# A change to a kernel

A Trainium2 kernel in Tile. Each change is traced through the code before it is run; then its result is given, and at the end why.

## The inputs

From the reference program:

~~~python
D_MODEL = 1024
BATCH = 1
SEQ = 256
DEPTH = 2
N_RET_HEADS = 4
RET_QK_DIM = D_MODEL // N_RET_HEADS
RET_V_DIM = 2 * RET_QK_DIM
RET_QK_TOTAL = N_RET_HEADS * RET_QK_DIM
RET_V_TOTAL = N_RET_HEADS * RET_V_DIM
RET_IN_WIDTH = 2 * RET_QK_TOTAL + 2 * RET_V_TOTAL
RET_CHUNK = 128
ROPE_BASE = 10000.0
POOL_WINDOWS = (2, 4, 8, 16)
POOL_GROUPS = len(POOL_WINDOWS)
POOL_GROUP_WIDTH = D_MODEL // POOL_GROUPS
D_FF = ((8 * D_MODEL // 3 + 255) // 256) * 256
N_EXPERTS = 8
TOP_K = 2
D_FF_EXPERT = 7 * D_MODEL // 2
MOE_BLOCK = 256
N_MOD = 6
EPS = 1e-6
N_A = (DEPTH + 1) // 2
N_B = DEPTH // 2
kernel_name = 'hybrid_retention_pool_moe_adaln'
_drawn_inputs = setup_inputs
def setup_inputs(seed: int = 0) -> dict:
    key = jax.random.key(seed)
    ks = jax.random.split(key, 24)
    f32 = jnp.float32
    nrm = lambda k, shape, s: jax.random.normal(k, shape, f32) * s
    D = D_MODEL
    return {
        'x': nrm(ks[0], (BATCH, SEQ, D), 1.0),
        'c': nrm(ks[1], (BATCH, D), 1.0),
        'ada_w': nrm(ks[2], (DEPTH, D, N_MOD * D), 0.5 * D ** -0.5),
        'ada_b': nrm(ks[3], (DEPTH, N_MOD * D), 0.01),
        'norm_gain': 1.0 + nrm(ks[4], (DEPTH, 2, D), 0.05),
        'ret_w_in': nrm(ks[5], (N_A, D, RET_IN_WIDTH), D ** -0.5),
        'ret_gn_gain': 1.0 + nrm(ks[6], (N_A, RET_V_TOTAL), 0.05),
        'ret_w_out': nrm(ks[7], (N_A, RET_V_TOTAL, D), RET_V_TOTAL ** -0.5),
        'ffn_w_gate': nrm(ks[8], (N_A, D, D_FF), D ** -0.5),
        'ffn_w_up': nrm(ks[9], (N_A, D, D_FF), D ** -0.5),
        'ffn_w_down': nrm(ks[10], (N_A, D_FF, D), D_FF ** -0.5),
        'pool_w': nrm(ks[11], (N_B, POOL_GROUPS, POOL_GROUP_WIDTH, POOL_GROUP_WIDTH), POOL_GROUP_WIDTH ** -0.5),
        'pool_b': nrm(ks[12], (N_B, POOL_GROUPS, POOL_GROUP_WIDTH), 0.01),
        'pool_scale': 1.0 + nrm(ks[13], (N_B, D), 0.1),
        'moe_router': nrm(ks[14], (N_B, D, N_EXPERTS), D ** -0.5),
        'moe_w_gate': nrm(ks[15], (N_B, N_EXPERTS, D, D_FF_EXPERT), D ** -0.5),
        'moe_w_up': nrm(ks[16], (N_B, N_EXPERTS, D, D_FF_EXPERT), D ** -0.5),
        'moe_w_down': nrm(ks[17], (N_B, N_EXPERTS, D_FF_EXPERT, D), D_FF_EXPERT ** -0.5),
        'final_norm_gain': 1.0 + nrm(ks[18], (D,), 0.05),
    }
def setup_inputs(seed=0):
    import zlib
    import numpy as np
    out = dict(_drawn_inputs(seed))
    spreads = {}
    factors = {'ada_b': 3.062, 'ret_gn_gain': 5.315, 'pool_b': 23.048, 'pool_scale': 2.676}
    for name, (base, spread) in spreads.items():
        noise = np.random.default_rng([zlib.crc32(name.encode()), seed]).standard_normal(out[name].shape)
        drawn = base * np.exp(spread * noise) if base else spread * noise
        out[name] = __import__('jax').numpy.asarray(drawn.astype(out[name].dtype))
    for name, factor in factors.items():
        out[name] = (out[name] * factor).astype(out[name].dtype)
    return out
~~~

## The kernel

This version passes the check below. Parts that the changes do not touch are left out, as marked.

~~~python
import math
from collections import deque
from contextlib import ExitStack, contextmanager, nullcontext
import concourse.bass as bass
import concourse.tile as tile
from concourse import mybir
from concourse.bass import ds
from concourse._compat import with_exitstack
F = mybir.dt.float32
R = mybir.dt.float32r
I32 = mybir.dt.int32
AF = mybir.ActivationFunctionType
# ... lines 13 to 15 left out
SP = mybir.EngineType.SP
P = 128
D = 1024
KD = D // P
T = 256
TB = T // P
EPS = 1e-6
NH = 4
DV = 512
DFF = 2816
NFB = DFF // 256
NE = 8
DFE = 3584
NJ = DFE // 512
WINDOWS = (2, 4, 8, 16)
C_GAIN, C_ADAB, C_PB, C_PS, C_FG, C_GN, C_RT = 0, 32, 128, 136, 144, 152, 168
N_COLS = C_RT + 64
K_ID, K_TRI, K_IOTA, K_LOW, K_DM = 0, 128, 256, 384, 448
K_CS = K_DM + NH * 384
K_BAND = K_CS + 2 * TB * P
N_CONST = K_BAND + 4 * 384
W_FIRST = (8, 4, 0, 2)
W_REST = (5, 9, 1, 3, 6, 10, 7, 11)
N_RAW, N_SPL, N_E8, N_OHT = 6, 3, 4, 4
HALF = P // 2
N_WIDE = 3
WIDE = tuple(0 < p <= N_WIDE for p in range(NE))
_wide = iter([(p, j) for p in range(1, N_WIDE + 1) for j in range(NJ)])
# ... lines 44 to 51 stand in the diff
    nc = tc.nc
    cst = ctx.enter_context(tc.tile_pool(name="cst", bufs=1))
    act = ctx.enter_context(tc.tile_pool(name="act", bufs=1))
    sm = ctx.enter_context(tc.tile_pool(name="sm", bufs=3))
    psA = ctx.enter_context(tc.tile_pool(name="psA", bufs=6, space=PSUM))
    psT = ctx.enter_context(tc.tile_pool(name="psT", bufs=2, space=PSUM))
    def bank():
        return psA.tile([P, 512], F, tag="a", name="bank")
    def tbank():
        return psT.tile([P, 512], F, tag="t", name="tbank")
    def buf(tag, shape, bufs=1, dt=F, name=None):
        return act.tile([P] + shape, dt, tag=tag, name=name or tag, bufs=bufs)
    def w2(shape, name, dt=F):
        return buf("w2", shape, 4, dt, name)
    c1 = act.tile([1, D], F, tag="g_row", name="c1", bufs=1)
    nc.sync.dma_start(c1, c_row)
    xs = cst.tile([P, TB, D], F, name="xs")
    for b in range(TB):
        nc.sync.dma_start(xs[:, b], x[b * P:(b + 1) * P, :])
    kp = cst.tile([P, K_DM], F, name="kp")
    ident = kp[:, K_ID:K_ID + P]
    col = cst.tile([P, N_COLS], F, name="col")
    nc.sync.dma_start(ident, const[:, K_ID:K_ID + P])
    ada_first = act.tile([P, 2048], F, tag="raw", name="raw", bufs=N_RAW)
    nc.sync.dma_start(ada_first, ada_0[0])
    nc.sync.dma_start(col, cols)
# ... lines 78 to 81 left out
    nc.vector.tensor_add(fold, ident[:, 0:HALF], ident[:, HALF:P])
    cb = buf("cb", [2048])[:, :D]
    silu_c = nc.scalar.activation(c1, c1, AF.Silu)
    for h in range(2):
        ps = tbank()
        nc.tensor.matmul(ps, one[0:1].to_broadcast([1, P]), c1[:, 512 * h:512 * (h + 1)], start=True, stop=True)
        nc.vector.tensor_copy(cb[:, 512 * h:512 * (h + 1)], ps)
    def split(hi, lo, src):
        return nc.scalar.activation(hi, src, AF.Copy), nc.vector.tensor_sub(lo, src, hi.bitcast(F))
    @contextmanager
    def behind(*instructions):
        with ExitStack() as s:
            for i in instructions:
# ... lines 95 to 100 stand in the diff
            ring.append((tag, bufs, uses - 1))
        t = buf(tag, [2048], bufs, name="raw")
        n = 1024 if in_halves else 2048
        for c in range(0, 2048, n):
            nc.sync.dma_start(t[:, c:c + n], src[:, c:c + n])
        return t
    def weights(src, step=2048, held=((), (), (), ()), in_halves=False):
# ... lines 108 to 115 stand in the diff
                    splits.append(split(hi[:, strip], lo[:, strip], t[:, strip]))
            parts.append((hi, lo))
        def at(c, n=512):
            hi, lo = parts[c // 2048]
            return hi[:, c % 2048:c % 2048 + n], lo[:, c % 2048:c % 2048 + n]
        at.splits = splits
        return at
    def mm3(ps, xh, xl, wh, wl, start, stop):
        nc.tensor.matmul(ps, xh, wh, start=start, stop=False)
        nc.tensor.matmul(ps, xh, wl, start=False, stop=False)
        nc.tensor.matmul(ps, xl, wh, start=False, stop=stop)
    mod = cst.tile([P, 96], F, name="mod")
    def ada_sums(src, ms, w=None):
        if w is None:
            w = load(src)
        for s, m in zip((w[:, :D], w[:, D:]), ms):
            nc.vector.scalar_tensor_tensor(s, s, 1.0, cb, op0=ALU.mult, op1=ALU.mult, accum_out=mod[:, m:m + 1])
    ada_done = 0
    def ada_next(n):
        nonlocal ada_done
        for _ in range(n):
            if ada_done < 40:
# ... lines 138 to 140 left out
                if m % 8 == 6:
                    s = slice(m - 6, m + 2)
                    nc.vector.tensor_add(mod[:, s], mod[:, s], col[:, C_ADAB + m - 6:C_ADAB + m + 2])
    def mcol(l, m):
        return mod[:, 48 * l + 8 * m:48 * l + 8 * m + 8]
    def row_to(ps, cols4):
        for i in range(4):
            nc.tensor.transpose(ps[:, i * P:(i + 1) * P], cols4[:, i:i + 1].to_broadcast([P, P]), ident)
    def row(r, cols8, bank_of=None):
        for h in range(0, KD, 4):
            ps = (bank_of or tbank)()
            row_to(ps, cols8[:, h:h + 4])
            nc.scalar.activation(r[:, h * P:(h + 4) * P], ps, AF.Copy)
        return r
    def gain_of(l, i):
        c = C_GAIN + (2 * l + i) * KD
        return col[:, c:c + KD]
    def acol(l, s, gain):
        a = cst.tile([P, KD], F, name=f"acol{l}{s}")
        nc.vector.scalar_tensor_tensor(a, mcol(l, s + 1), 1.0, gain, op0=ALU.add, op1=ALU.mult)
        return a
    def rstd_of(ss, scale, n=1):
        v = sm.tile([P, n], F, tag="var", name="var")
        nc.vector.tensor_scalar(v, ss, scale, EPS, op0=ALU.mult, op1=ALU.add)
        s = sm.tile([P, n], F, tag="sd", name="sd")
        root = nc.scalar.activation(s, v, AF.Sqrt)
# ... lines 167 to 169 left out
    def norm_scale(b, junk):
        ss = sm.tile([P, 2], F, tag="ss", name="ss")
        v = sm.tile([P, 1], F, tag="var", name="var")
        for n in range(2):
            c = slice(512 * n, 512 * (n + 1))
            nc.scalar.activation(junk(n), xs[:, b, c], AF.Square, scale=D ** -0.5, accum_out=ss[:, n:n + 1])
            if n == 0:
                nc.vector.tensor_scalar(v, ss[:, 0:1], EPS, None, op0=ALU.add)
        s = sm.tile([P, 1], F, tag="sd", name="sd")
        root = nc.scalar.activation(s, ss[:, 1:2], AF.Sqrt, bias=v)
# ... lines 180 to 182 left out
    def table(func, after):
        t = sm.tile([P, 1], F, tag="tab", name="tab")
        nc.scalar.activation(t, after, func, scale=0.0)
    def normed(xn, b):
        rs, root = norm_scale(b, lambda n: xn[:, b, 512 * n:512 * (n + 1)])
        return root, nc.vector.tensor_scalar_mul(xn[:, b], xs[:, b], rs), rs
    def hT_parts():
        return buf("T_h", [KD, T], dt=R), buf("T_l", [KD, T], dt=R)
    def mod_f(vector, out, ps, a, s, k):
        if vector:
            nc.vector.tensor_scalar(out, ps, a[:, k:k + 1], s[:, k:k + 1], op0=ALU.mult, op1=ALU.add)
        else:
            nc.scalar.activation(out, ps, AF.Identity, scale=a[:, k:k + 1], bias=s[:, k:k + 1])
    def mod_T(hi, lo, ps, a, s, k, vector=False):
        t = w2([ps.shape[1]], "hT_f")
        mod_f(vector, t, ps, a, s, k)
        return split(hi, lo, t)
    def transpose4(src):
        ps = tbank()
        for i in range(4):
            nc.tensor.transpose(ps[:, i * P:(i + 1) * P], src[:, i * P:(i + 1) * P], ident)
        return ps
    def tok(b):
        return slice(b * P, (b + 1) * P)
    with behind(silu_c):
        table(AF.Sqrt, one)
    xn = buf("a8", [TB, D], 2, name="xn")
# ... lines 210 to 213 left out
    xT = buf("e8", [KD, T], N_E8, name="xT")
    for b in range(TB):
        for g in range(0, KD, 4):
            ps = transpose4(xn[:, b, g * P:(g + 4) * P])
            nc.scalar.activation(xT[:, g:g + 4, tok(b)], ps.rearrange("p (c t) -> p c t", c=4), AF.Copy)
    scale1 = cst.tile([P, KD], F, name="scale1")
    nc.vector.tensor_scalar(scale1, col[:, C_ADAB + 8:C_ADAB + 16], 1.0, None, op0=ALU.add)
    first = [[tbank() for _ in range(TB)]] + [[bank() for _ in range(TB)] for _ in range(3)]
    for k in range(KD):
        ada_sums(ada_0[k], (k, 8 + k), None if k else ada_first)
        nc.scalar.activation(mod[:, k:k + 1], mod[:, k:k + 1], AF.Identity, bias=col[:, C_ADAB + k:C_ADAB + k + 1])
        nc.vector.scalar_tensor_tensor(a1[:, k:k + 1], mod[:, 8 + k:9 + k], scale1[:, k:k + 1], gain_of(0, 0)[:, k:k + 1],
                                       op0=ALU.add, op1=ALU.mult)
        h_k = mod_T(hh[:, k], hl[:, k], xT[:, k], a1, mod, k)
        at = weights(w_0[k], 1024, held=((), h_k))
        for f in range(4):
            wh, wl = at(512 * f)
            for b in range(TB):
                mm3(first[f][b], hh[:, k, tok(b)], hl[:, k, tok(b)], wh, wl, k == 0, k == KD - 1)
    kd = buf("kd", [K_BAND - K_DM])
    nc.sync.dma_start(kd, const[:, K_DM:K_BAND])
    nc.sync.dma_start(kp[:, P:K_DM], const[:, P:K_DM])
    def rotary(pss):
        for b in range(TB):
            c0 = K_CS - K_DM + 2 * P * b
            cs = kd[:, c0:c0 + 2 * P].rearrange("p (s o d) -> p s o d", s=2, o=1)
            psv = pss[b].rearrange("p (a d) -> p a d", d=P)
            pc = w2([2, 2, P], "rot_c")
            qs = w2([2, 2, P], "rot_s")
            for d, i in ((pc, 0), (qs, 1)):
                nc.vector.tensor_mul(d.rearrange("p h s d -> p (h s) d"), psv, cs[:, i].to_broadcast([P, 4, P]))
            o = w2([2, 2, P], "rot_o")
# ... lines 246 to 248 left out
            yield b, ps.rearrange("p (c t) -> p c t", c=4)
    def win_done(f, pss, st):
        if f < 4:
            if f < 2:
                st["qk"] = buf("qk", [2, 4, T])
            d = st["qk"][:, f // 2]
            for b, ps in rotary(pss):
                nc.scalar.activation(d[:, :, tok(b)], ps, AF.Copy)
        else:
            h = f % 4
            if f"vy{h}" not in st:
                st[f"vy{h}"] = buf("a8", [2, TB, DV], 2)
            for b in range(TB):
                if f < 8:
                    nc.scalar.activation(st[f"vy{h}"][:, 0, b], pss[b], AF.Copy)
                else:
                    nc.scalar.activation(st[f"vy{h}"][:, 1, b], pss[b], AF.Silu)
    def scores(h, st):
        ps = tbank()
        i0 = 2 * (h % 2)
        q, k = st["qk"][:, 0], st["qk"][:, 1]
        for i in (i0, i0 + 1):
            nc.tensor.matmul(ps[:, 0:256], k[:, i, 0:P], q[:, i, :], start=(i == i0), stop=(i > i0))
        for i in (i0, i0 + 1):
            nc.tensor.matmul(ps[:, 256:384], k[:, i, P:T], q[:, i, P:T], start=(i == i0), stop=(i > i0))
        s = st[f"s{h}"] = buf("dT", [384], 2, name="sT")
        nc.vector.tensor_mul(s, ps[:, 0:384], kd[:, 384 * h:384 * (h + 1)])
    def attend(h, st):
# ... lines 277 to 290 left out
        rs, _ = rstd_of(mv[:, :, 1], 1.0, TB)
        for b in range(TB):
            nc.scalar.activation(y[:, b], y[:, b], AF.Copy, scale=rs[:, b:b + 1])
            ps = transpose4(y[:, b])
            for i in range(4):
                gain = col[:, C_GN + 4 * h + i:C_GN + 4 * h + i + 1]
                p1, hi = ps[:, i * P:(i + 1) * P], yT[:, 0, i, tok(b)]
# ... lines 298 to 305 left out
    st = {}
# ... lines 307 to 310 left out
    after = {0: [(attend, 0)], 2: [(attend, 1)], 4: [(scores, 2), (scores, 3)], 6: [(attend, 2)], 7: [(attend, 3)]}
    for i, f in enumerate(W_REST):
        at = weights(w_in[i])
# ... lines 314 to 324 left out
    for h in range(NH):
        yT = st[f"yT{h}"]
        at = weights(w_out[h])
        last = h == NH - 1
        steps = [(i, b) for i in range(4) for b in range(TB)]
        if last:
            steps = [(i, b) for b in range(TB) for i in range(4)]
# ... lines 332 to 342 left out
    for b in range(TB):
        root, scaled, _ = normed(xn, b)
# ... lines 345 to 349 left out
        else:
            with behind(root):
                table(AF.Silu, xs[:, b, 0:1])
        for g in range(0, KD, 4):
            ps = transpose4(xn[:, b, g * P:(g + 4) * P])
            for i in range(4):
                k = g + i
                h_done = mod_T(hh[:, k, tok(b)], hl[:, k, tok(b)], ps[:, i * P:(i + 1) * P], a, mcol(0, 3), k, i % 2)
    acc = [[bank() for _ in range(2)] for _ in range(TB)]
    def ffn_T(hd):
        ps = tbank().rearrange("p (c t) -> p c t", c=2)
        for b in range(TB):
            for c in range(2):
                nc.tensor.transpose(ps[:, c, tok(b)], hd[:, b, c * P:(c + 1) * P], ident)
        th = buf("dT", [2, 2, T], 2, R, name="dT")
        split(th[:, 0], th[:, 1], ps)
        return th
    def gu_block(j, hd_before):
        at = weights(f_gu[j], **{} if j else dict(step=1024, held=(early, early, late, late)))
        hd = w2([TB, 256], "ffn_h")
        pss = [bank() for _ in range(TB)]
        th = None
        steps = [(b, k) for b in range(TB) for k in range(KD)] if j == 0 else [(b, k) for k in range(KD) for b in range(TB)]
        for i, (b, k) in enumerate(steps):
            if i == 8 and j:
                th = ffn_T(hd_before)
            wh, wl = at(512 * k)
            mm3(pss[b], hh[:, k, tok(b)], hl[:, k, tok(b)], wh, wl, k == 0, k == KD - 1)
        for b in range(TB):
            sg = w2([256], "sg")
            nc.scalar.activation(sg, pss[b][:, 0:256], AF.Silu)
            nc.vector.tensor_mul(hd[:, b], pss[b][:, 256:512], sg)
        return hd, th
    def down_weights(j):
        return weights(f_dn[:, 2048 * j:2048 * (j + 1)])
    def down_block(j, at, th, c, b):
        for n in range(2):
            wh, wl = at(1024 * c + 512 * n)
            mm3(acc[b][n], th[:, 0, c, tok(b)], th[:, 1, c, tok(b)], wh, wl, j == 0 and c == 0, j == NFB - 1 and c == 1)
    hd = None
    for j in range(NFB):
        hd, th = gu_block(j, hd)
        if 0 < j < NFB - 1:
            at = down_weights(j - 1)
            for c in range(2):
                for b in range(TB):
                    down_block(j - 1, at, th, c, b)
        with behind(*h_done):
            ada_next(ADA_F[j])
        if j == 7:
            g_row = row(buf("g_row", [D]), mcol(0, 5))
            gs = cst.tile([P, KD], F, name="gs")
            nc.vector.tensor_mul(gs, mcol(1, 2), col[:, C_PS:C_PS + KD])
            gsb = cst.tile([P, KD], F, name="gsb")
            nc.vector.tensor_mul(gsb, gs, col[:, C_PB:C_PB + KD])
            r = buf("qk", [2, D], name="pool_rows")
            gs_row, gsb_row = row(r[:, 0], gs), row(r[:, 1], gsb)
            a_p, s_p = acol(1, 0, gain_of(1, 0)), mcol(1, 0)
        if j == 9:
            assert ada_done == 40
            a_m, s_m = acol(1, 3, gain_of(1, 1)), mcol(1, 3)
            rt0 = col[:, C_RT:C_RT + NE * KD].rearrange("p (k e) -> p k e", e=NE)
            rt = cst.tile([P, KD, NE], F, name="rt")
            nc.vector.tensor_mul(rt, rt0, a_m.rearrange("p (k o) -> p k o", o=1).to_broadcast([P, KD, NE]))
            ps = tbank()
# ... lines 415 to 419 left out
    table(AF.Sqrt, hd[:, 1, 0:1])
    last = [(NFB - 2, down_weights(NFB - 2), th)]
    kb = buf("cb", [2048], name="kb")[:, :N_CONST - K_BAND]
    nc.sync.dma_start(kb, const[:, K_BAND:N_CONST])
    wp = load(pool_w)
# ... lines 425 to 428 left out
    last.append((NFB - 1, down_weights(NFB - 1), ffn_T(hd)))
    for b in range(TB):
        for j, at, th in last:
            for c in range(2):
                down_block(j, at, th, c, b)
    xn = buf("T_l", [TB, D], name="xn_p")
    hT = buf("a8", [TB, KD, P], 2, name="hT_p")
    hw = buf("kd", [TB, D], name="hw")
    for b in range(TB):
# ... lines 438 to 440 left out
        nc.vector.tensor_add(xs[:, b], xs[:, b], gsb_row)
    ring.append(ring.popleft())
    r = buf("raw", [2, D], N_RAW, name="m_rows")
    am_row, sm_row = row(r[:, 0], a_m, bank), row(r[:, 1], s_m, bank)
    xm = buf("T_h", [TB, D], name="xm")
    xT = []
    def turn_xs(b):
        xT.append(buf("dT", [KD, P], 2, name="xT_r"))
        for g in range(0, KD, 4):
            ps = transpose4(xs[:, b, g * P:(g + 4) * P])
# ... lines 451 to 453 left out
            else:
                nc.scalar.activation(d, ps.rearrange("p (c t) -> p c t", c=4), AF.Copy)
    def band(ps, n, rows, src, start, stop):
        for i in range(2):
            g = 2 * n + i
            nc.tensor.matmul(ps[:, 256 * i:256 * (i + 1)], kb[:, 384 * g:384 * (g + 1)][:, rows],
                             src[:, 256 * g:256 * (g + 1)], start=(start and i == 0), stop=(stop and i == 1))
    for b in range(TB):
        pooled = [bank() for _ in range(2)]
# ... lines 463 to 466 left out
        if b:
            for n in range(2):
                band(pooled[n], n, slice(2 * P, 3 * P), hw[:, 0], True, False)
            turn_xs(0)
        for n in range(2):
            ps = bank()
# ... lines 473 to 477 left out
            nc.scalar.activation(hw[:, b, 512 * n:512 * (n + 1)], ps, AF.Copy)
        for n in range(2):
            band(pooled[n], n, slice(b * P, (b + 1) * P), hw[:, b], b == 0, True)
            c = slice(512 * n, 512 * (n + 1))
            nc.vector.tensor_add(xs[:, b, c], xs[:, b, c], pooled[n])
            nc.vector.tensor_mul(xm[:, b, c], xs[:, b, c], am_row[:, c])
    lg = cst.tile([P, TB, NE], F, name="lg")
    turn_xs(1)
    for b in range(TB):
        rs, root = norm_scale(b, lambda n: w2([512], "junk"))
        ps = tbank()
        for k in range(KD):
            nc.tensor.matmul(ps[:, 0:NE], xT[b][:, k], rt[:, k], start=(k == 0), stop=(k == KD - 1))
        nc.vector.scalar_tensor_tensor(lg[:, b], ps[:, 0:NE], rs, lg0, op0=ALU.mult, op1=ALU.add)
        if b == 0:
            for c in (slice(0, 512), slice(512, 1024)):
                nc.vector.scalar_tensor_tensor(xm[:, b, c], xm[:, b, c], rs, sm_row[:, c], op0=ALU.mult, op1=ALU.add)
# ... lines 495 to 498 left out
    above = buf("oh", [TB, NE, 2, NE], name="above")
    gt, eq = above[:, :, :, 0], above[:, :, :, 1]
    low = kp[:, K_LOW:K_LOW + 64].rearrange("p (o e j) -> p o e j", o=1, e=NE).to_broadcast([P, TB, NE, NE])
    nc.vector.tensor_tensor(eq, lg_j, lg_e, op=ALU.is_equal)
    nc.vector.tensor_tensor(gt, lg_j, lg_e, op=ALU.is_gt)
    nc.vector.tensor_mul(eq, eq, low)
    sel = small([TB, NE], "sel")
    nc.vector.tensor_reduce(sel, above.rearrange("p b e i j -> p b e (i j)"), axis=AX.X, op=ALU.add)
# ... lines 507 to 538 stand in the diff
    nc.tensor.matmul(ps[:, 8:16], tri, sel[:, 1], start=True, stop=False)
    nc.tensor.matmul(ps[:, 8:16], ones, sel[:, 0], start=False, stop=True)
    slot = small([TB, NE], "slot")
    nc.vector.tensor_copy(slot, ps[:, 0:16].rearrange("p (b e) -> p b e", b=TB))
    iota = kp[:, K_IOTA:K_IOTA + P]
    def gating():
        mx = small([TB], "mx")
        nc.vector.tensor_reduce(mx, lg, axis=AX.X, op=ALU.max)
        gate = small([TB, NE], "gate")
        bc = lambda a: a.rearrange("p (b o) -> p b o", o=1).to_broadcast([P, TB, NE])
        nc.vector.tensor_sub(gate, lg, bc(mx))
        nc.scalar.activation(gate, gate, AF.Exp)
        nc.vector.tensor_mul(gate, gate, sel)
        den = small([TB], "den")
        nc.vector.tensor_reduce(den, gate, axis=AX.X, op=ALU.add)
# ... lines 554 to 565 stand in the diff
        tmp = buf("oh", [4 * N * N], name="tmp")
        over = tmp[:, 0:2 * N * N].rearrange("p (e i j) -> p e i j", e=N, i=2)
        nc.vector.tensor_tensor(over[:, :, 1], cj, ce, op=ALU.is_equal)
        nc.vector.tensor_tensor(over[:, :, 0], cj, ce, op=ALU.is_gt)
        lower = kp[:, K_LOW:K_LOW + 64].rearrange("p (e j) -> p e j", e=NE)[:, 1:, 1:]
# ... lines 571 to 576 stand in the diff
        part = tmp[:, 3 * N * N:].rearrange("p (r e) -> p r e", r=N)
        def take(a, out):
            nc.vector.tensor_mul(part, at, a.rearrange("p (o e) -> p o e", o=1).to_broadcast([P, N, N]))
            nc.vector.tensor_reduce(out, part, axis=AX.X, op=ALU.add)
        place = small([N], "place")
# ... lines 582 to 593 stand in the diff
        nc.vector.tensor_scalar(room[:, 1:], room[:, 1:], float(HALF), None, op0=ALU.add)
        more = small([NE], "more")
        nc.vector.tensor_sub(more, cnt, room)
        most = small([1], "most")
        nc.vector.tensor_reduce(most, more, axis=AX.X, op=ALU.max)
# ... lines 599 to 605 stand in the diff
            if narrow:
                nc.vector.tensor_scalar(oh[:, b].rearrange("p (o s) -> p o s", o=2),
                                        iota[:, 0:HALF].rearrange("p (o s) -> p o s", o=1).to_broadcast([P, 2, HALF]),
                                        slots[b], sels[b], op0=ALU.is_equal, op1=ALU.mult)
            else:
# ... lines 611 to 640 stand in the diff
    def up(at, xe, narrow=False):
        ps = bank()
        for k in range(KD):
            wh, wl = at(512 * k)
            if narrow:
                mm2(ps, xe[:, k], wh, wl, k == 0, k == KD - 1)
# ... lines 647 to 655 stand in the diff
    def moe_T(hd):
# ... lines 657 to 663 stand in the diff
        return t
    def fold_T(gu):
        ps = tbank().rearrange("p (g c t) -> p g c t", g=2, c=4)
        for i, a in enumerate(gu):
            for c in range(4):
                nc.tensor.matmul(ps[:, i, c], a[:, c * P:(c + 1) * P], fold, start=True, stop=True)
        sg = w2([4, HALF], "sg_n")
# ... lines 671 to 679 stand in the diff
                wh, wl = at(1024 * c + 512 * n)
                if narrow:
# ... lines 682 to 705 stand in the diff
    ready = {0: prepare(xe_of(0), pick(slot, 0), pick(sel, 0), True)}
# ... lines 707 to 782 stand in the diff
            rs, _ = norm_scale(b, lambda n: o[:, 512 * n:512 * (n + 1)])
            for c in (slice(0, 512), slice(512, 1024)):
                nc.vector.scalar_tensor_tensor(o[:, c], xs[:, b, c], rs, f_row[:, c], op0=ALU.mult, op1=ALU.mult)
                nc.sync.dma_start(out[b * P:(b + 1) * P, c], o[:, c])
    finish()
    most = nc.values_load(most_i[0:1, 0:1], min_val=0, max_val=T,
                          skip_runtime_bounds_check_because="a count of 256 tokens at most")
    with tc.If(most > 0):
        slot2 = cst.tile([P, TB, NE], F, name="slot2")
        nc.vector.tensor_sub(slot2, slot, room.rearrange("p (o e) -> p o e", o=1).to_broadcast([P, TB, NE]))
        with tc.For_i(0, NE, 1) as e:
            se = sm.tile([P, TB, 1], F, tag="slot_e", name="slot_e")
            nc.vector.tensor_copy(se, slot2[:, :, ds(e, 1)])
            ge = sm.tile([P, TB, 1], F, tag="gate_e", name="gate_e")
            nc.vector.tensor_copy(ge, gate[:, :, ds(e, 1)])
            sl = sm.tile([P, TB, 1], F, tag="sel_e", name="sel_e")
            nc.vector.tensor_copy(sl, sel[:, :, ds(e, 1)])
            xe, ohT, steps = prepare(buf("a8", [2, KD, P], 2, R, name="xe"), [se[:, b] for b in range(TB)],
                                     [sl[:, b] for b in range(TB)])
            for step in steps:
                step()
# ... lines 804 to 812 stand in the diff
    import numpy as np
    f32 = np.float32
    k = np.zeros((P, N_CONST), f32)
    k[:, K_ID:K_ID + P] = np.eye(P)
    k[:, K_TRI:K_TRI + P] = np.triu(np.ones((P, P)), 1)
    k[:, K_IOTA:K_IOTA + P] = np.arange(P)
    k[:, K_LOW:K_LOW + 64] = np.tril(np.ones((NE, NE)), -1).reshape(1, 64)
    t = np.arange(T)
    for g, w in enumerate(WINDOWS):
        m = ((t[None, :] >= t[:, None]) & (t[None, :] - t[:, None] < w)) / np.minimum(t + 1, w)[None, :].astype(np.float64)
        m = m - np.eye(T)
# ... lines 824 to 834 left out
    half = 128
    inv = f32(10000.0) ** (-np.arange(half, dtype=f32) / f32(half))
# ... lines 837 to 842 left out
def _layout(i):
    import numpy as np
    A = {n: np.asarray(a) for n, a in i.items()}
    def cols(a):
        return np.ascontiguousarray(a.reshape(-1, P).T)
# ... lines 848 to 850 left out
    r = {"x": A["x"].reshape(T, D)}
# ... lines 852 to 854 left out
    r["c_row"] = A["c"].reshape(1, D)
    r["const"] = _constants()
    w = A["ada_w"].transpose(0, 2, 1).reshape(96, P, D)
    r["ada_0"] = w[:16].reshape(2, KD, P, D).transpose(1, 2, 0, 3).reshape(KD, P, 2048)
    r["ada"] = w[16:].reshape(40, 2, P, D).transpose(0, 2, 1, 3).reshape(40, P, 2048)
# ... lines 860 to 862 left out
    r["w_out"] = A["ret_w_out"][0].reshape(4, 4, P, D).transpose(0, 2, 1, 3).reshape(4, P, 4096)
    r["f_gu"] = np.concatenate([tiles(A[n][0], 256) for n in ("ffn_w_gate", "ffn_w_up")], 3).reshape(NFB, P, 4096)
    r["f_dn"] = A["ffn_w_down"][0].reshape(22, P, D).transpose(1, 0, 2).reshape(P, 22 * D)
    r["pool_w"] = A["pool_w"][0].reshape(4, 2, P, 256).transpose(2, 0, 1, 3).reshape(P, 2048)
    for n, s in (("m_g", "moe_w_gate"), ("m_u", "moe_w_up")):
        r[n] = A[s][0].reshape(NE, KD, P, NJ, 512).transpose(0, 3, 2, 1, 4).reshape(NE * NJ * P, 4096)
    r["m_d"] = A["moe_w_down"][0].reshape(NE, NJ, 4, P, D).transpose(0, 1, 3, 2, 4).reshape(NE * NJ * P, 4096)
    return {n: np.ascontiguousarray(a) for n, a in r.items()}
def kernel(**inputs):
# ... lines 872 to 875 left out
    for name, a in _layout(inputs).items():
        arrays[f"in_{name}_dram"] = a
        args.append(nc.dram_tensor(f"in_{name}_dram", a.shape, mybir.dt.from_np(a.dtype), kind="ExternalInput").ap())
    args.append(nc.dram_tensor("out_0_dram", (T, D), F, kind="ExternalOutput").ap())
# ... lines 880 to 882 left out
    return r.results[0]["out_0_dram"].reshape(1, T, D)
~~~

## The check

Each version is built for the chip and then run in the instruction-level simulator with its race detector on. The run must end, and the outputs must be finite and agree with the reference within bounds. A version can fail by a data race, a semaphore race, a deadlock, NaN or inf, wrong values, a read of memory that it has not written, or a refusal by the build. The simulator fills memory that was never written with NaN and refuses most reads of bytes that still belong to an earlier tile. Tile gives a tile its slot at its first write; tiles of one tag take their slots in the order in which the code first writes them, while other ready work may be reordered; a deadlock over slots is found when the kernel is built.

## Change 1, to the kernel above

~~~diff
--- before.py
+++ after.py
@@ -44,8 +44,11 @@
 _narrow = iter([(p, j) for p in range(N_WIDE + 1, NE) for j in range(NJ)])
 BLOCKS = [(0, j) for j in range(NJ)] + [next(_wide if t % 7 in (0, 2, 4) else _narrow) for t in range(7 * NJ)]
 assert len(set(BLOCKS)) == NE * NJ and BLOCKS[-1] == (NE - 1, NJ - 1)
+PROGRAM = [("d", BLOCKS[i - 2]) if what == "d" else (what, BLOCKS[i]) for i in range(NE * NJ + 2) for what in "gud"
+           if (i > 1 if what == "d" else i < NE * NJ)]
+AHEAD = 4
 ALWAYS = math.inf
-SPARE = ((8, "a8", 2, 2), (11, "kd", 1, 3), (12, "qk", 1, 10), (12, "cb", 1, ALWAYS), (9, "T_l", 1, ALWAYS))
+SPARE = ((8, "a8", 2, 2), (11, "kd", 1, 3))
 ADA_B, ADA_O, ADA_F = (1, 1, 1, 1, 1, 1, 1, 1), (3, 3, 0, 0), (0, 0, 4, 4, 3, 3, 3, 3, 3, 3, 0)
 @with_exitstack
 def trunk(ctx, tc, x, cols, c_row, const, ada_0, ada, w_0, w_in, w_out, f_gu, f_dn, pool_w, m_g, m_u, m_d, out):
@@ -95,6 +98,11 @@
                 s.enter_context(tc.issue_after(i.ins))
             yield
     ring = deque([("raw", N_RAW, ALWAYS)] * N_RAW)
+    halves = deque([("w_hi", "w_lo", N_SPL)] * N_SPL)
+    def halves_of():
+        tag_hi, tag_lo, bufs = halves[0]
+        halves.rotate(-1)
+        return buf(tag_hi, [2048], bufs, R, name="w_hi"), buf(tag_lo, [2048], bufs, R, name="w_lo")
     def load(src, in_halves=False):
         tag, bufs, uses = ring.popleft()
         if uses > 1:
@@ -108,8 +116,7 @@
         parts, splits = [], []
         for h in range(0, src.shape[1], 2048):
             t = load(src[:, h:h + 2048], in_halves)
-            hi = buf("w_hi", [2048], N_SPL, R)
-            lo = buf("w_lo", [2048], N_SPL, R)
+            hi, lo = halves_of()
             for c in range(0, 2048, step):
                 strip = slice(c, c + step)
                 with behind(*held[len(splits)]):
@@ -507,32 +514,36 @@
     chosen = nc.vector.tensor_scalar(sel, sel, 2.0, None, op0=ALU.is_lt)
     for c in (slice(0, 512), slice(512, 1024)):
         nc.vector.scalar_tensor_tensor(xm[:, 1, c], xm[:, 1, c], rs, sm_row[:, c], op0=ALU.mult, op1=ALU.add)
-    n_blocks = NE * NJ
     expert = [0] + [None] * (NE - 1)
     def sources():
-        def rows(a, i):
-            p, j = BLOCKS[i]
-            if p == 0:
-                return a[j * P:(j + 1) * P, :]
-            if expert[p] is None:
-                expert[p] = nc.values_load(place_i[0:1, p - 1:p], engines=[SP], min_val=1, max_val=NE - 1,
+        for what, (p, j) in PROGRAM:
+            a = dict(g=m_g, u=m_u, d=m_d)[what]
+            if p and expert[p] is None:
+                expert[p] = nc.values_load(known[0][0:1, p - 1:p], engines=[SP], min_val=1, max_val=NE - 1,
                                            skip_runtime_bounds_check_because="a permutation of 1 to 7")
-            return a[ds((expert[p] * NJ + j) * P, P), :]
-        for i in range(n_blocks + 2):
-            if i < n_blocks:
-                yield rows(m_g, i)
-                yield rows(m_u, i)
-            if i > 1:
-                yield rows(m_d, i - 2)
-    srcs = sources()
+            rows = a[ds((expert[p] * NJ + j) * P, P), :] if p else a[j * P:(j + 1) * P, :]
+            for h in range(2):
+                yield rows[:, 2048 * h:2048 * (h + 1)]
+    halves.append(("cb", "T_l", 1))
     once = [ring[i][:2] + (1,) for i in range(2)]
     ring.rotate(-2)
     for place, *spare in SPARE:
         ring.insert(place, tuple(spare))
     ring.extendleft(reversed(once))
-    ps = tbank()
-    for _ in range(2):
-        nc.tensor.matmul(ps, ident, xs[:, 1, 0:512], start=True, stop=True)
+    feed, stream = sources(), deque()
+    def fetch(step=2048):
+        src = next(feed, None)
+        if src is not None:
+            t, (hi, lo) = load(src), halves_of()
+            for c in range(0, 2048, step):
+                split(hi[:, c:c + step], lo[:, c:c + step], t[:, c:c + step])
+            stream.append((hi, lo))
+    def next_weights():
+        pair = [stream.popleft() for _ in range(2)]
+        def at(c, n=512):
+            hi, lo = pair[c // 2048]
+            return hi[:, c % 2048:c % 2048 + n], lo[:, c % 2048:c % 2048 + n]
+        return at
     ps = tbank()
     tri = kp[:, K_TRI:K_TRI + P]
     nc.tensor.matmul(ps[:, 0:8], tri, sel[:, 0], start=True, stop=True)
@@ -554,12 +565,13 @@
         nc.vector.reciprocal(den, den)
         nc.vector.tensor_mul(gate, gate, bc(den))
         return gate, row(buf("g_row", [D], name="g2_row"), mcol(1, 5))
-    def ordering():
+    def ordering(known):
         N = NE - 1
         ps = tbank()
         for b in range(TB):
             nc.tensor.matmul(ps[:, 0:NE], ones, sel[:, b], start=(b == 0), stop=(b == TB - 1))
         cnt = small([NE], "cnt")
+        yield
         nc.vector.tensor_copy(cnt, ps[:, 0:NE])
         cj = cnt[:, 1:].rearrange("p (o j) -> p o j", o=1).to_broadcast([P, N, N])
         ce = cnt[:, 1:].rearrange("p (e o) -> p e o", o=1).to_broadcast([P, N, N])
@@ -571,6 +583,7 @@
         nc.vector.tensor_mul(over[:, :, 1], over[:, :, 1], lower)
         rank = small([N], "rank")
         nc.vector.tensor_reduce(rank, over.rearrange("p e i j -> p e (i j)"), axis=AX.X, op=ALU.add)
+        yield
         at = tmp[:, 2 * N * N:3 * N * N].rearrange("p (r e) -> p r e", r=N)
         nc.vector.tensor_tensor(at, rank.rearrange("p (o e) -> p o e", o=1).to_broadcast([P, N, N]),
                                 iota[:, 0:N].rearrange("p (r o) -> p r o", o=1).to_broadcast([P, N, N]), op=ALU.is_equal)
@@ -582,12 +595,14 @@
         take(iota[:, 1:NE], place)
         place_i = cst.tile([P, N], I32, name="place_i")
         nc.vector.tensor_copy(place_i, place)
+        yield
         placed = []
         for name, a in (("slot", slot), ("sel", sel), ("gate", gate)):
             t = small([TB, N], name + "_p")
             for b in range(TB):
                 take(a[:, b, 1:], t[:, b])
             placed.append(t)
+            yield
         room = small([NE], "room")
         nc.vector.memset(room[:, 0:1], float(HALF))
         nc.vector.tensor_scalar(room[:, 1:], rank, float(N_WIDE), float(HALF), op0=ALU.is_lt, op1=ALU.mult)
@@ -599,7 +614,7 @@
         nc.vector.tensor_scalar(most, most, 0.0, None, op0=ALU.max)
         most_i = cst.tile([P, 1], I32, name="most_i")
         nc.vector.tensor_copy(most_i, most)
-        return place_i, placed, room, most_i
+        known.extend([place_i, placed, room, most_i])
     def one_hot(slots, sels, narrow):
         oh = buf("oh", [TB, P])
         for b in range(TB):
@@ -611,30 +626,35 @@
                 nc.vector.tensor_scalar(oh[:, b], iota, slots[b], sels[b], op0=ALU.is_equal, op1=ALU.mult)
         return oh
     def prepare(xe, slots, sels, narrow=False):
-        oh = None
         ohT = buf("ohT", [T], N_OHT, R)
         ns = HALF if narrow else P
+        st = {}
+        def hot():
+            st["oh"] = one_hot(slots, sels, narrow)
         def gather(n):
-            nonlocal oh
-            if n == 0:
-                oh = one_hot(slots, sels, narrow)
-            ps = tbank()[:, 0:4 * ns]
+            oh = st["oh"]
+            ps = st[n] = tbank()[:, 0:4 * ns]
             for i in range(4):
                 c = slice(P * (4 * n + i), P * (4 * n + i + 1))
                 for b in range(TB):
                     nc.tensor.matmul(ps[:, i * ns:(i + 1) * ns], xm[:, b, c], oh[:, b, 0:ns], start=(b == 0), stop=(b == TB - 1))
-            ps = ps.rearrange("p (c t) -> p c t", c=4)
+            return True
+        def parts(n):
+            ps = st.pop(n).rearrange("p (c t) -> p c t", c=4)
             k = slice(4 * n, 4 * (n + 1))
             if narrow:
                 split(xe[:, k, 0], xe[:, k, 1], ps)
             else:
                 split(xe[:, 0, k], xe[:, 1, k], ps)
         def back():
-            ps = tbank()
+            oh = st.pop("oh")
+            ps = st["back"] = tbank()
             for b in range(TB):
                 nc.tensor.transpose(ps[:, tok(b)], oh[:, b], ident)
-            nc.scalar.activation(ohT, ps[:, 0:T], AF.Copy)
-        return xe, ohT, [lambda n=n: gather(n) for n in range(2)] + [back]
+            return True
+        def back_out():
+            nc.scalar.activation(ohT, st.pop("back")[:, 0:T], AF.Copy)
+        return xe, ohT, [hot, lambda: gather(0), lambda: parts(0), lambda: gather(1), lambda: parts(1) or back(), back_out]
     def mm2(ps, x, wh, wl, start, stop):
         nc.tensor.matmul(ps, x, wh, start=start, stop=False)
         nc.tensor.matmul(ps, x, wl, start=False, stop=stop)
@@ -647,9 +667,11 @@
             else:
                 mm3(ps, xe[:, 0, k], xe[:, 1, k], wh, wl, k == 0, k == KD - 1)
         return ps
-    def hidden(pg, pu):
+    def silu(pg):
         sg = w2([512], "sg")
         nc.scalar.activation(sg, pg, AF.Silu)
+        return sg
+    def hidden(sg, pu):
         hd = w2([512], "moe_h")
         nc.vector.tensor_mul(hd, pu, sg)
         return hd
@@ -657,7 +679,7 @@
         ps = transpose4(hd)
         th = buf("dT", [2, 4, P], 2, R, name="dT")
         split(th[:, 0], th[:, 1], ps.rearrange("p (c t) -> p c t", c=4))
-        return th
+        yield th
     def take_out(ps, name):
         t = w2([512], name)
         nc.scalar.activation(t, ps, AF.Copy)
@@ -671,9 +693,10 @@
         nc.scalar.activation(sg, ps[:, 0], AF.Silu)
         hd = w2([4, HALF], "h_n")
         nc.vector.tensor_mul(hd, ps[:, 1], sg)
+        yield None
         th = buf("dT", [4, 2, HALF], 2, R, name="dT")
         split(th[:, :, 0], th[:, :, 1], hd)
-        return th
+        yield th
     def down(at, th, ye, first, last, narrow=False):
         for c in range(4):
             for n in range(2):
@@ -682,24 +705,41 @@
                     mm2(ye[n], th[:, c], wh, wl, first and c == 0, last and c == 3)
                 else:
                     mm3(ye[n], th[:, 0, c], th[:, 1, c], wh, wl, first and c == 0, last and c == 3)
-    def combine(ye, ohT, gates, g2_row, last=False):
-        yp = buf("kd", [1 if last else 2, D], dt=F if last else R, name="yp")
-        def take(n):
-            c = slice(512 * n, 512 * (n + 1))
-            t = yp[:, 0, c] if last else w2([512], "y_g")
-            nc.vector.tensor_mul(t, ye[n], g2_row[:, c])
-            if not last:
-                split(yp[:, 0, c], yp[:, 1, c], t)
+    def combine(ye, ohT, gates, g2_row, y_g, last=False):
+        st = {}
+        half = lambda n: slice(512 * n, 512 * (n + 1))
+        def scaled():
+            to = y_g
+            if last:
+                st["yp"] = buf("kd", [1, D], name="yp")
+                to = st["yp"][:, 0]
+            for n in range(2):
+                nc.vector.tensor_mul(to[:, half(n)], ye[n], g2_row[:, half(n)])
+        def upper():
+            st["yp"] = buf("kd", [2, D], dt=R, name="yp")
+            for n in range(2):
+                nc.scalar.activation(st["yp"][:, 0, half(n)], y_g[:, half(n)], AF.Copy)
+        def lower():
+            yp = st["yp"]
+            for n in range(2):
+                nc.vector.tensor_sub(yp[:, 1, half(n)], y_g[:, half(n)], yp[:, 0, half(n)].bitcast(F))
         def give(n, b):
-            c = slice(512 * n, 512 * (n + 1))
-            ps = tbank()
+            ps, yp = tbank(), st["yp"]
+            st["ps"] = ps
             if last:
-                nc.tensor.matmul(ps, ohT[:, tok(b)].bitcast(F), yp[:, 0, c], start=True, stop=True)
+                nc.tensor.matmul(ps, ohT[:, tok(b)].bitcast(F), yp[:, 0, half(n)], start=True, stop=True)
             else:
-                nc.tensor.matmul(ps, ohT[:, tok(b)], yp[:, 0, c], start=True, stop=False)
-                nc.tensor.matmul(ps, ohT[:, tok(b)], yp[:, 1, c], start=False, stop=True)
-            nc.vector.scalar_tensor_tensor(xs[:, b, c], ps, gates[b], xs[:, b, c], op0=ALU.mult, op1=ALU.add)
-        return [lambda: (take(0), take(1))] + [lambda n=n, b=b: give(n, b) for n in range(2) for b in range(TB)]
+                for i in range(2):
+                    nc.tensor.matmul(ps, ohT[:, tok(b)], yp[:, i, half(n)], start=(i == 0), stop=(i == 1))
+            return True
+        def add(n, b):
+            c = half(n)
+            nc.vector.scalar_tensor_tensor(xs[:, b, c], st.pop("ps"), gates[b], xs[:, b, c], op0=ALU.mult, op1=ALU.add)
+        steps = [scaled] if last else [scaled, upper, lower]
+        for n in range(2):
+            for b in range(TB):
+                steps += [lambda n=n, b=b: give(n, b), lambda n=n, b=b: add(n, b)]
+        return steps
     pick = lambda a, e: [a[:, b, e:e + 1] for b in range(TB)]
     xe_n = buf("a8", [2, KD, 2, HALF], 2, R, name="xe_n")
     xe_of = lambda p: buf("a8", [2, KD, P], 2, R, name="xe") if WIDE[p] else xe_n[:, (p > 0) * (p + 1) % 2]
@@ -707,76 +747,87 @@
     for run in ready[0][2]:
         run()
     with behind(root, chosen):
-        coming = weights(next(srcs), 1024)
-    def behind_next():
-        return behind(*coming.splits[len(coming.splits) // 2]) if coming else nullcontext()
-    def advance():
-        nonlocal coming
-        at, src = coming, next(srcs, None)
-        coming = None if src is None else weights(src)
-        return at
+        for _ in range(2):
+            fetch(1024)
     steps, first_steps = [], []
+    held = None
     def step():
-        if first_steps or steps:
-            (first_steps or steps).pop(0)()
-    def turned_of(i, parts):
-        return moe_T(parts) if WIDE[BLOCKS[i][0]] else fold_T(parts)
+        nonlocal held
+        queue = held or first_steps or steps
+        if queue:
+            held = queue if queue.pop(0)() else None
     def picked(a, placed, p):
         return pick(a, 0) if p == 0 else pick(placed, p - 1)
-    outs, ths = {}, {}
-    def down_of(i):
-        p, j = BLOCKS[i]
-        if j == 0:
-            outs[p] = [bank(), bank()]
-        down(advance(), ths.pop(i), outs[p], j == 0, j == NJ - 1, not WIDE[p])
-        if j == NJ - 1 and p < NE - 1:
-            while steps:
-                steps.pop(0)()
-            steps.extend(combine(outs[p], ready[p][1], picked(gate, gate_p, p), g2_row))
-            steps.pop(0)()
+    y_gs = buf("qk", [2, D], name="y_g")
+    gates, mid, ths, outs, known = {}, {}, {}, {}, []
+    turning = None
+    def finish_combine(p):
+        steps.extend(combine(outs[p], ready[p][1], picked(gate, known[1][2], p), g2_row, y_gs[:, len(outs) % 2], p == NE - 1))
     def prepare_next(p):
+        slot_p, sel_p, _ = known[1]
         ready[p] = prepare(xe_of(p), pick(slot_p, p - 1), pick(sel_p, p - 1), not WIDE[p])
         first_steps.extend(ready[p][2])
-    mid = None
-    for i, (p, j) in enumerate(BLOCKS):
-        wide = WIDE[p]
-        pg = up(advance(), ready[p][0], not wide)
-        with behind_next():
-            if not wide:
-                g_out = take_out(pg, "g_out")
-            if i:
-                ths[i - 1] = turned_of(i - 1, mid)
+    def turn(block=None):
+        nonlocal turning
+        if block is not None:
+            turning = block, (moe_T if WIDE[block[0]] else fold_T)(mid.pop(block))
+        if turning is not None:
+            th = next(turning[1])
+            if th is not None:
+                ths[turning[0]] = th
+                turning = None
+    with tc.manual_schedule():
+        while len(stream) < AHEAD:
+            fetch()
+        for n, (what, block) in enumerate(PROGRAM):
+            p, j = block
+            wide = WIDE[p]
+            if what == "d":
+                if j == 0:
+                    outs[p] = [bank(), bank()]
+                if block == BLOCKS[-1]:
+                    turn(block)
+                    while block not in ths:
+                        turn()
+                down(next_weights(), ths.pop(block), outs[p], j == 0, j == NJ - 1, not wide)
+                fetch()
+                if j == NJ - 1:
+                    while p == NE - 1 and (first_steps or steps):
+                        step()
+                    finish_combine(p)
+                    if p < NE - 1:
+                        steps.pop(-11)()
+            else:
+                if what == "g":
+                    while held or first_steps and first_steps[0] in ready[p][2]:
+                        step()
+                ps = up(next_weights(), ready[p][0], not wide)
+                fetch()
+                i = BLOCKS.index(block)
+                if what == "g":
+                    gates[block] = silu(ps) if wide else take_out(ps, "g_out")
+                    if i:
+                        turn(BLOCKS[i - 1])
+                else:
+                    sg = gates.pop(block)
+                    mid[block] = hidden(sg, ps) if wide else (sg, take_out(ps, "u_out"))
+                    turn()
+                    if block == (0, 0):
+                        gate, g2_row = gating()
+                        steps.extend([lambda it=ordering(known): next(it, None)] * 8)
+                    if p == 0 and j == 4:
+                        prepare_next(1)
+                    if p == 0 and j == 5:
+                        prepare_next(N_WIDE + 1)
+                    if wide and j == NJ - 1 and p < N_WIDE or not wide and j == 4 and N_WIDE < p < NE - 1:
+                        prepare_next(p + 1)
             step()
-        pu = up(advance(), ready[p][0], not wide)
-        with behind_next():
-            mid = hidden(pg, pu) if wide else (g_out, take_out(pu, "u_out"))
-            if p == 0 and j == 4:
-                prepare_next(1)
-            if p == 0 and j == 5:
-                prepare_next(N_WIDE + 1)
-            if wide and j == NJ - 1 and p < N_WIDE or not wide and j == 4 and N_WIDE < p < NE - 1:
-                prepare_next(p + 1)
+            fetch()
+        f_row = row(buf("raw", [2048], N_RAW, name="f_row")[:, :D], col[:, C_FG:C_FG + KD])
+        table(AF.Sqrt, xs[:, 0, 0:1])
+        while steps:
             step()
-        if i > 1:
-            down_of(i - 2)
-            step()
-        if i == 1:
-            with behind_next():
-                gate, g2_row = gating()
-                place_i, (slot_p, sel_p, gate_p), room, most_i = ordering()
-        if i == n_blocks - 8:
-            f_row = row(buf("qk", [D], name="f_row"), col[:, C_FG:C_FG + KD])
-    ths[n_blocks - 1] = turned_of(n_blocks - 1, mid)
-    down_of(n_blocks - 2)
-    while steps:
-        step()
-    last = coming
-    down_of(n_blocks - 1)
-    steps += combine(outs[NE - 1], ready[NE - 1][1], picked(gate, gate_p, NE - 1), g2_row, True)
-    with behind(last.splits[-1][0]):
-        table(AF.Sqrt, xs[:, 0, 0:1])
-    while steps:
-        step()
+    place_i, _, room, most_i = known
     def finish():
         for b in range(TB):
             o = buf("a8", [D], 2, name="o")
@@ -804,9 +855,9 @@
             ye = [bank(), bank()]
             for j in range(NJ):
                 at = ds((e * NJ + j) * P, P)
-                hd = hidden(up(weights(m_g[at, :]), xe), up(weights(m_u[at, :]), xe))
-                down(weights(m_d[at, :]), moe_T(hd), ye, j == 0, j == NJ - 1)
-            for step in combine(ye, ohT, [ge[:, b] for b in range(TB)], g2_row):
+                hd = hidden(silu(up(weights(m_g[at, :]), xe)), up(weights(m_u[at, :]), xe))
+                down(weights(m_d[at, :]), next(moe_T(hd)), ye, j == 0, j == NJ - 1)
+            for step in combine(ye, ohT, [ge[:, b] for b in range(TB)], g2_row, y_gs[:, 0]):
                 step()
         finish()
 def _constants():
~~~

### Trace

1. Inventory, hunk by hunk.
   - Header: adds `PROGRAM` and `AHEAD = 4`; `SPARE` drops `qk`, `cb` and `T_l`.
   - `halves`/`halves_of`: weight halves come from a deque, and `weights` uses it.
   - `sources`/`fetch`/`next_weights`: a half-block stream; `halves.append(("cb", "T_l", 1))`; two warming matmuls go.
   - `ordering` becomes a generator filling `known`.
   - `prepare` becomes six steps; PSUM from `tbank` crosses steps.
   - `silu`/`hidden` are split; `moe_T` and `fold_T` become generators.
   - `combine` becomes 11 steps (9 if last), with `y_g` in tag `qk`.
   - The main loop runs under `tc.manual_schedule()`; `f_row` moves to tag `raw`.
   - The overflow loop uses the new signatures.

2. Program order. For each i, `PROGRAM` gives g(i), u(i), then d(i-2) once i > 1. That is 168 elements of two halves each, so 336 halves. Two fetches come before the manual block, the `while` brings the stream to 4, each element pops 2 and calls `fetch` twice. At the end `next(feed, None)` returns None. The counts agree.

3. Does a written-order schedule deadlock over the halves? The deque is w, w, w, cb/T_l. At the start h0, h1, h2 take w and h3 takes cb/T_l. Element 0 pops h0 and h1, and `up(next_weights(), ...)` issues every reader before `fetch()`, so h4 and h5 wait only on earlier matmuls. Element 1 consumes h2 and h3, then h6 takes w and h7 takes cb/T_l. Every wait points backwards. The old owners, `kb` in `cb` and `xn_p` in `T_l`, have their printed readers in the pool section. All shapes are 2048 four-byte elements.

4. The ring. The ring holds ten entries by then, six `raw` and four `e8`; with the two `once` entries in front as loads 0 and 1, load 10 is a8, 13 is kd, 22 is the last a8, 25 kd, 36 the last kd. Each loaded tile is read by the `split` in its own `fetch`. Load 36 belongs to element 18. The first `yp` in `kd` follows d(0,6), at i = 8, element 24. The first wide `xe` in `a8` is prepared after element 11, later than load 22 (element 11's weights, fetched earlier). `xe_n` keeps one a8 slot and the other is free by then.

5. Is `known` filled before `sources` indexes it? `[lambda it=ordering(known): next(it, None)] * 8` evaluates the default once, so all eight share one generator. It yields six times and extends `known` on call 7. Call 1 runs at element 1, call 7 at element 7. The first p > 0 row is g(1,0), element 19, fetched about two elements earlier. `prepare_next(1)` reads `known[1]` at element 11. For p = 0, `if p and expert[p] is None` short-circuits. All of these come after call 7.

6. PSUM tag t, two slots. `gather`, `back` and `give` return True, so `held` makes the very next `step` their reader. Between them only `turn` can take a bank, and `transpose4`/`fold_T` issue its readers before yielding. `ordering` keeps its bank from call 1 to call 2, with only the turn of block (0,0) between. `gating` runs before call 1. The maximum is two.

7. PSUM tag a, six slots. At most one wide and one narrow expert accumulate: four banks, plus the g or u bank, which is copied out in its own element. Handover: non-last `combine` returns 3 + 8 = 11 steps, so `steps.pop(-11)()` is exactly the new `scaled`, which reads `ye` at once. p = 4 ends at t = 12, its d at t = 14; d(5,0) comes at t = 15. Six suffice.

8. Tag w2, four slots, narrow run. At g(i), `g_out`(i) joins `g_out`, `u_out` of i-1, with one slot free; `fold_T` issues its matmuls, which free two more, then writes `sg_n` and `h_n`. `u_out`(i) follows, and `turn()` reads `h_n`. A wide block needs fewer. Tag dT, two slots: th(i+1) is written while th(i) lives; d(i) ends it before th(i+2). At the end d(54) precedes `turn(BLOCKS[-1])`.

9. Gather state. `xe_n` indices for p = 0, 4, 5, 6, 7 are 0, 1, 0, 1, 0. Narrow p = 5 runs t = 13 to 24, and p = 7 is prepared at t = 33, so no live half is overwritten. Before g(p,0) the loop `while held or first_steps and first_steps[0] in ready[p][2]` drains p's steps. Two preparations overlap only for p = 1 and 4, queued in the order of use. Tag `oh` has one slot: `ordering`'s `tmp` ends at call 6, before `hot` of p = 1, and each `back` precedes the next `hot`.

10. `ohT`, four slots, is the tightest count. p = 2, prepared at t = 14 and written by t = 16, sits with 1, 4, 5; expert 0 combined from t = 1. p = 4's ten steps begin at g of t = 16 and end at t = 18. p = 6 is prepared at t = 20, so its `ohT` sits with 1, 5, 2. p = 7 at t = 33 sits with 2, 6, 3; expert 5, combined from t = 26, is done. The `ohT` wait therefore never refers to a later reader.

11. `y_gs` halves. `len(outs) % 2` at the finishes of 0, 4, 1, 5, 2, 6, 3 is 1, 1, 0, 1, 0, 1, 0. The close pair, p = 4 at t = 14 and p = 1 at t = 16, differ. The 4-to-5 reuse is t = 14 to 26, with `lower` of 4 long issued. `yp` in `kd` has one buffer: p = 1's `upper` stands behind p = 4's last `add` in the queue. For p = 7 the `while` drains `steps` before its 9 steps are added, and `scaled` then takes `kd`.

12. Values and legality. `upper` writes float32r through ScalarE, `lower` subtracts it bitcast to float32, and the matmuls read float32r as before. `scaled` and `add` have one PSUM input each, which the Trainium skill allows for VectorE. Groups inside a bank still open and close one after another, so one `start` does not cut into an open sum. The removed warming matmuls wrote a tile no printed line reads.

13. Tail. `f_row` takes one raw slot, leaving five for the overflow loads. `place_i, _, room, most_i = known` matches four entries. The loop calls `next(moe_T(hd))`, which yields the tile at once, and writes `y_gs[:, 0]` before reading it. `for step in steps` rebinds `step` only after its last use as the scheduler. The lines defining `small` and the whole of `manual_schedule` are not shown.

14. Weighing. No step left a fault open. The riskiest new access is a slot wait under the written order, above all `ohT` with four live tiles; it closes because the queue finishes p = 4's `add` steps at t = 18, before `prepare_next(6)` at t = 20. What remains is the unseen behaviour of the manual schedule. The forecast is that the version should pass.

Verdict before the run: it passes the check (chance of passing: 77 in 100).

### Result

The version deadlocked.

~~~text
DeadlockException: Deadlock detected!
Tile raw_10280 (needed by I-10229, BassTileLoopBlock from kernel.py::844) is waiting for a slot of tag 'raw' (without tag= or offset=, a tile's tag is its name) of pool 'act' (bufs=6); only 1 of that tag's slots is held (by f_row_10163), but this control-flow block can't start until as many are free as its body uses.
If the tiles on a line above must be live at the same time, raise bufs= for their tag or give some of them another tag.
  line 931, in kernel: with tile.TileContext(nc) as tc:
~~~

## Trying a fix

The message says that the loop block cannot start: its body uses more `raw` slots than are free, and `f_row` holds 1 of the 6. The `For_i` body makes 7 x 3 `weights` calls, 42 half loads. By then the a8, kd and `once` entries of `ring` are spent, so those loads cycle through the six `raw` and four `e8` entries. The second `finish()` reads `f_row` after the loop, so its slot stays held across it. The change moved `f_row` from `qk` to `raw` because `y_gs` took `qk`; step 13's five slots do not suffice. The row needs a home that outlives the loop and that the body does not allocate. `y_gs` already lives that long, and the loop passes only `y_gs[:, 0]` to `combine`; its other half needs no new space.

~~~diff
--- before.py
+++ after.py
@@ -824,5 +824,5 @@
             step()
             fetch()
-        f_row = row(buf("raw", [2048], N_RAW, name="f_row")[:, :D], col[:, C_FG:C_FG + KD])
+        f_row = row(y_gs[:, 1], col[:, C_FG:C_FG + KD])
         table(AF.Sqrt, xs[:, 0, 0:1])
         while steps:
~~~

All six `raw` slots can come free before the loop. The earlier experts' `combine` steps are drained before expert 7's are queued, and the last `combine` ignores `y_g`, so no one needs `y_gs[:, 1]` when the row is written. The loop writes only half 0. The patch adds no space or slot. What remains is a second fault hidden behind the deadlock, in the overflow loop or under the manual schedule, which the first build never reached. Chance of passing: 82 in 100.

The patched version passed the check.

The run confirms that the build and the check pass with the row in `y_gs[:, 1]`; it does not show whether `most > 0` sent the program through the overflow loop, and no run of the patched version on a chip is shown. It cures the fault and gives up no part of the change. "which the first build never reached" is too wide for the ordering: `f_row` already held its slot, so the scheduled section before it, if it keeps the written order, had been ordered. The ordering of the overflow loop's body and the run in the simulator had not been reached.

## Why change 1 failed

The rule comes from the message: this control-flow block can't start until as many `raw` slots are free as its body uses. A tile whose reader after the loop depends on the loop, as the second `finish()` does through `xs`, cannot release its slot first, so this wait never ends, however the body would rotate its loads. Before the change `f_row` was safe because its tag was `qk`, of which the loop body allocated no tile: the 10 uses of the `qk` entry in `SPARE` were spent long before it.

On a chip. The build stops while the instructions are being ordered, so no program exists and nothing reaches a chip.

The trace in hindsight. Step 13 failed. It wrote "`f_row` takes one raw slot, leaving five for the overflow loads" and assumed that five rotating slots suffice, as they would in straight-line code. It did not ask how many slots the loop body claims, nor when `f_row` is released.

The printed code held both answers: `ring` by then still has its six `raw` entries, and the second `finish()` stands after `For_i` inside the `If`. Asking why the earlier line used `qk` would have pointed the same way. The rule that a block waits for all its slots at once is stated only by the message.

Step 14 wrote "No step left a fault open", which was false, and ranked `ohT` as the riskiest slot wait. The scheduled section had been traced at length, while the tail had one short step and its `raw` slots one sentence. The recount in step 11 (`y_gs` halves) agrees with the printed code; the patched version rests on it, since half 1 was last used for expert 6.

To carry over. When a change moves a long-lived tile to another tag, count the slots of that tag used by every later control-flow block that starts before the tile's last reader. The slots held, when the block starts, by tiles that its body does not use plus those its body uses must not exceed `bufs`.
